# A change to a kernel

A Trainium2 kernel in raw Bass. Each change is traced through the code before it is run; then its result is given, and at the end why.

## The inputs

From the reference program:

~~~python
D_MODEL = 1024
BATCH = 1
SEQ = 512
DEPTH = 1
HGRN_KDIM = 128
HGRN_VDIM = 128
HGRN_HEADS = D_MODEL // HGRN_KDIM
HGRN_WIDTH = HGRN_HEADS * HGRN_KDIM
GLA_CHUNK = 64
SG_CHUNK = 128
SG_GROUP_CH = 128
SG_GROUPS = D_MODEL // SG_GROUP_CH
SG_WIDTH = SG_GROUPS * SG_GROUP_CH
IN_SPLITS = (HGRN_WIDTH, HGRN_WIDTH, HGRN_WIDTH, HGRN_WIDTH, HGRN_WIDTH,
             SG_WIDTH, SG_WIDTH, SG_WIDTH, D_MODEL, D_MODEL)
IN_WIDTH = 5 * HGRN_WIDTH + 3 * SG_WIDTH + 2 * D_MODEL
RMS_EPS = 1e-6
LN_EPS = 1e-5
LB_FLOOR = 1e-20
DEPTH_2 = 2
GRID_W = 64
CTX_LEN = 256
N_MIXERS = 2
BLK = 128
WINDOW = 128
ROPE_BASE = 10000.0
EPS = 1e-6
NEG_INF = -1e30
A_HEADS = 16
A_KV_HEADS = 4
A_GROUP = A_HEADS // A_KV_HEADS
A_HEAD_DIM = 64
A_WIDTH = A_HEADS * A_HEAD_DIM
A_KV_WIDTH = A_KV_HEADS * A_HEAD_DIM
A_IN = A_WIDTH + 2 * A_KV_WIDTH + A_WIDTH
B_HEADS = 16
B_NOPE = 64
B_ROPE = 32
B_V = 64
B_Q_RANK = 256
B_KV_RANK = 128
B_WIDTH = B_HEADS * B_V
_drawn_inputs = setup_inputs
def setup_inputs(seed=0):
    out = dict(first_inputs(seed))
    for name, value in second_inputs(seed + 1).items():
        if name != "x":
            out[name + "_2"] = value
    return out
def setup_inputs(seed=0):
    import zlib
    import numpy as np
    out = dict(_drawn_inputs(seed))
    spreads = {}
    factors = {'gnorm_w': 3.68,
     'ln_w': 5.623,
     'ln_b': 8.0,
     'b_s': 3.073,
     'norm_g_0_2': 8.0,
     'ada_b_0_2': 3.962,
     'a_sinks_0_2': 8.0,
     'norm_g_1_2': 8.0,
     'ada_b_1_2': 5.299,
     'b_q_norm_1_2': 8.0,
     'b_kv_norm_1_2': 8.0}
    for name, (base, spread) in spreads.items():
        noise = np.random.default_rng([zlib.crc32(name.encode()), seed]).standard_normal(out[name].shape)
        drawn = base * np.exp(spread * noise) if base else spread * noise
        out[name] = __import__('jax').numpy.asarray(drawn.astype(out[name].dtype))
    for name, factor in factors.items():
        out[name] = (out[name] * factor).astype(out[name].dtype)
    return out
~~~

## The kernel

This version passes the check below. Parts that the changes do not touch are left out, as marked.

~~~python
import concourse.bass as bass
from concourse import mybir
from contextlib import ExitStack
F32 = mybir.dt.float32
F32R = mybir.dt.float32r
U8 = mybir.dt.uint8
ACT = mybir.ActivationFunctionType
ALU = mybir.AluOpType
AX = mybir.AxisListType
P = 128
D = 1024
KT = D // P
S = 512
NT = S // P
C = 256
HEADS = 8
PAIRS = HEADS // 2
GCH = 8
STRIP = 256
RMS_EPS = 1e-6
LN_EPS = 1e-5
LB_FLOOR = 1e-20
# ... lines 23 to 28 left out
A_HEADS, A_KV, A_HD, A_GROUP = 16, 4, 64, 4
B_HEADS, B_NOPE, B_ROPE, B_V, B_QR, B_KVR = 16, 64, 32, 64, 256, 128
B_QK = B_NOPE + B_ROPE
ALL = C + S
NC = C // P
BLK = 128
NEG_INF = -1e30
EPS = 1e-6
class Phase:
    def __init__(self, before, iters, strips, counted=True):
# ... lines 39 to 44 left out
        self.t0 = before.t0 + before.iters * before.per if before else 0
# ... lines 46 to 60 left out
def block_kernel(nc, t):
    ctx = ExitStack()
    with ctx:
# ... lines 64 to 74 left out
        raw = at("raw", [P, 2, 2048], F32, r_raw)
# ... lines 76 to 113 left out
        wsT = at("wsT", [P, GCH, P], F32, r_s + 16 * KB)
        r_masks = region(7 * P)
        ident = at("ident", [P, P], F32, region(512))
# ... lines 117 to 127 left out
        xcT = at("xcT", [P, KT, C], F32, r_s + 8 * KB)
# ... lines 129 to 139 left out
        A_QUADS = A_KV * (NC + NT)
# ... lines 141 to 185 left out
        x_st = at("x_st", [P, 3, NT, 2], F32, r_masks + 0)
        c_st = at("c_st", [P, 3, NC], F32, r_masks + 96)
        e_st = at("e_st", [P, 3, NT + NC], F32, r_masks + 128)
        q_st = at("q_st", [P, 3, NT], F32, r_masks + 224)
        kv_st = at("kv_st", [P, 3, NT + NC], F32, r_masks + 288)
# ... lines 191 to 194 left out
        f_inv = at("f_inv", [P, 3, NT], F32, region(64))
        x_again = at("x_again", [P, NT, D], F32, r_s)
        x1T = xT
        ones = at("ones", [P, P], F32, region(512))
        masks = at("masks", [P, 7, P], U8, r_masks)
        masks_f = at("masks_f", [P, 7, P], F32, r_ya)
        vec_rows = at("vec_rows", [P, P], F32, r_tmp)
        vec = at("vec", [P, P], F32, region(512))
        ROW, rows = {}, 0
# ... lines 204 to 210 left out
        def cols(name):
            a, n = ROW[name]
            return vec[:, a:a + n]
        lb_raw = at("lb_raw", [P, 2, HEADS], F32, region(64))
        lb_exp = at("lb_exp", [P, 2, HEADS], F32, region(64))
        lb_sum = at("lb_sum", [P, 2, HEADS], F32, region(64))
        lb_soft = at("lb_soft", [P, 2, HEADS], F32, region(64))
        lb = at("lb", [P, 2, HEADS], F32, region(64))
        lb_floor = at("lb_floor", [P, 2, HEADS], F32, region(64))
        lb_rest = at("lb_rest", [P, 2, HEADS], F32, region(64))
        ada = at("ada", [P, 96], F32, region(384))
        c_sig = at("c_sig", [P, 2, KT], F32, region(64))
        r_gms = region(64)
        g_ms = at("g_ms", [P, 2, 2 * NT], F32, r_gms)
        x0_st = at("x0_st", [P, 3, NT], F32, r_gms)
        c_raw = cols("c_2").tensor[:, ROW["c_2"][0]:ROW["c_2"][0] + 16].rearrange("p (o k) -> p o k", o=2)
        cT = at("cT", [P, 2 * KT + 32], F32, region(192))
# ... lines 228 to 230 left out
        pick2 = at("pick2", [P, 2], F32, region(32))
        v_stat = at("v_stat", [P, NT, 2], F32, r_mv)
        v_rstd = at("v_rstd", [P, NT], F32, r_mv + 32)
        ln_rows = at("ln_rows", [P, P], F32, r_tmp + 512)
# ... lines 235 to 237 left out
        ps = ctx.enter_context(nc.psum_tensor("ps", [P, 8, S], F32))
        def sem(name):
            return ctx.enter_context(nc.semaphore(name))
# ... lines 241 to 248 left out
        s_czero = sem("s_czero")
        s_free = sem("s_free")
        s_sig = sem("s_sig")
        s_pre = sem("s_pre")
        s_const = sem("s_const")
        s_ones = sem("s_ones")
        s_vt = sem("s_vt")
        s_setup = sem("s_setup")
# ... lines 257 to 262 stand in the diff
        s_xe = sem("s_xe")
        s_sq = sem("s_sq")
# ... lines 265 to 283 left out
        s_wst = sem("s_wst")
# ... lines 285 to 304 left out
        s_ct = sem("s_ct")
        s_ctx = sem("s_ctx")
        s_csq = sem("s_csq")
        s_cinv = sem("s_cinv")
# ... lines 309 to 313 left out
        s_xinv = sem("s_xinv")
# ... lines 315 to 319 left out
        s_einv = sem("s_einv")
# ... lines 321 to 324 left out
        s_qinv = sem("s_qinv")
# ... lines 326 to 329 left out
        s_kvinv = sem("s_kvinv")
# ... lines 331 to 349 left out
        s_apv = sem("s_apv")
# ... lines 351 to 381 left out
        s_finv = sem("s_finv")
# ... lines 383 to 386 left out
        s_dve = sem("s_dve")
# ... lines 388 to 405 left out
        b_in = Phase(a_out, 1, ("cq", "kv"))
        b_g = Phase(b_in, 2, ("g", "g"))
        b_v = Phase(b_g, 1, ("v", "v"), counted=False)
        b_up = Phase(b_v, B_HEADS // 4, ("up", "up"), counted=False)
        b_out = Phase(b_up, 2, ("o", "o"))
        b_out.n0 -= B_HEADS // 2
        def quad_blocks(i):
            return list(range(NC)) + (list(range(max(i - 1, NC), min(i + 2, NC + NT))) if i >= NC else [])
        QUADS = [(g, i) for g in range(A_KV) for i in range(NC + NT)]
        BLOCKS = [[(g, b) for b in quad_blocks(i)] for g, i in QUADS]
        FIRST = [sum(len(b) for b in BLOCKS[:x]) for x in range(A_QUADS + 1)]
        def key_parts(k, i):
            n, lo = P * len(quad_blocks(i)), max(i - 1, NC) * P
            if i < NC or lo == C:
# ... lines 420 to 424 left out
        def k_of(a, slot, n=STRIP):
            return a[:, slot, 0:KT * n].rearrange("p (k n) -> p k n", k=KT)
        @block.sync
        def _(sp):
            sp.dma_start(ident[:, :], t["ident"]).then_inc(s_const, 16)
# ... lines 430 to 442 stand in the diff
                    kinds = (tuple(ph.strips[s - 2:s]) if s >= 2 else
                             tuple(ph.strips[-2:] if not (isinstance(it, int) and it == 0) else ph.last)[s:] + tuple(ph.strips[:s]))
                    splits = sum(k != "ada" for k in kinds)
                    if kinds[0] == "ada":
                        sp.wait_ge(s_ada, ph.a(it, s) - (2 - splits) + 1)
                    else:
                        sp.wait_ge(s_lo, ph.k(it, s) - splits + 1)
                for dst, part in src:
                    sp.dma_start(dst, part).then_inc(s_raw[s % 2], 16 * (2 // len(src)))
            def heads_it(it, s0=0):
                for s, kind in list(enumerate(HEAD_STRIPS))[s0:]:
                    c = heads.a(it, s) * STRIP if kind == "ada" else it * STRIP + IN[kind]
                    if not isinstance(it, int):
                        c = sp.snap(c)
                    src = (ada0 if kind == "ada" else w_in)[:, :, bass.ds(c, STRIP)]
                    load(heads, it, s, [(k_of(raw, s % 2), src)])
            sp.dma_start(wsT[:, :, :], t["w_s"][0, :, :, :].rearrange("g t s -> t g s")).then_inc(s_ws, 16)
            sp.dma_start(masks_f[:, :, :], t["masks"].rearrange("l p s -> p l s")).then_inc(s_mskf, 16)
            heads_it(0, 1)
            sp.dma_start(bs_all[:, :, :].rearrange("p g t -> p (g t)"), t["b_s"].rearrange("o g t -> o (g t)").partition_broadcast(P)).then_inc(s_lnp, 16)
            with sp.Fori(1, PAIRS) as it:
# ... lines 464 to 496 left out
            sp.dma_start(c_tok[:, :, :], t["ctx_2"][0, :, :].rearrange("(n p) d -> p n d", p=P)).then_inc(s_in2, 16)
            sp.wait_ge(s_xt, 2 * KT)
            sp.dma_start(cos_a[:, :], t["cos_a"]).then_inc(s_taba, 16)
            sp.dma_start(sin_a[:, :], t["sin_a"]).then_inc(s_taba, 16)
            sp.dma_start(sink8[:, :], t["a_sinks_0_2"].partition_broadcast(P)).then_inc(s_taba, 16)
            def cols_of(w, c, n=STRIP):
                return w.rearrange("(k p) n -> p k n", p=P)[:, :, c:c + n]
            def plain(ph, w, c0):
                for it in range(ph.iters):
                    for s in range(2):
                        load(ph, it, s, [(k_of(raw, s % 2), cols_of(w, c0 + (2 * it + s) * STRIP))])
            plain(a_q, t["a_w_in_0_2"], 0)
            plain(a_kv, t["a_w_in_0_2"], A_HEADS * A_HD)
            plain(a_g, t["a_w_in_0_2"], A_HEADS * A_HD + 2 * A_KV * A_HD)
            sp.wait_ge(s_free, a_g.t0)
            sp.dma_start(mask_a[:, :], t["mask_a"]).then_inc(s_mska, 16)
            def out_strip(n):
                load(a_out, n // 2, n % 2, [(k_of(raw, n % 2), cols_of(t["a_w_o_0_2"], n * STRIP))])
            for n in range(3):
                out_strip(n)
            for g in range(1, A_KV):
                for half in range(2):
                    low, up_ = slice(half * A_HD, (half + 1) * A_HD), slice((1 - half) * A_HD, (2 - half) * A_HD)
# ... lines 520 to 535 stand in the diff
            for m in range(B_HEADS // 2):
                if m >= 2:
                    sp.wait_ge(s_lo, b_up.k0 + m - 1)
                src = uq[:, :, 2 * m * B_QK:(2 * m + 2) * B_QK].rearrange("p k (h c) -> p k h c", h=2)
                dst = raw[:, m % 2, UP:UP + 4 * P].rearrange("p (k h c) -> p k h c", k=2, h=2)
                for h in range(2):
                    sp.dma_start(dst[:, :, h, 0:B_QK], src[:, :, h, :]).then_inc(s_rup[m % 2], 16)
                    sp.dma_start(dst[:, :, h, B_QK:P], src[:, :, h, B_NOPE:B_QK]).then_inc(s_rup[m % 2], 16)
                sp.dma_start(raw[:, m % 2, UP + 4 * P:UP + 6 * P], t["b_w_ukv_1_2"][:, 2 * m * P:(2 * m + 2) * P]).then_inc(s_rup[m % 2], 16)
            plain(b_out, t["b_w_o_1_2"], 0)
            for n in range(NT):
                for h in range(2):
                    sp.wait_ge(s_fe[h], n + 1)
                    sp.dma_start(t["out"][0, n * P:(n + 1) * P, h * S:(h + 1) * S], out_tok[:, n, h * S:(h + 1) * S]).then_inc(s_out, 16)
            sp.wait_ge(s_out, 32 * NT)
        @block.scalar
        def _(act):
            def hi(ph, it, s, used=None, c=slice(0, 2 * D)):
                act.wait_ge(s_raw[s % 2], 16 * ph.n(it, s) + 32 - 16 * (s % 2))
                done = ph.t(it, s) - 2
                if used:
                    act.wait_ge(*used)
# ... lines 558 to 563 stand in the diff
            for n in range(NT):
                act.wait_ge(s_x[n], 16)
# ... lines 566 to 571 stand in the diff
                nc.scalar.activation(x_tok[:, n, :], x_tok[:, n, :], ACT.Copy, scale=x0_st[:, 2, n:n + 1]).then_inc(s_xsa, 1)
            act.wait_ge(s_raw[0], 32)
            for n in range(2):
                hi_half(n)
            act.wait_ge(s_vec, 1)
# ... lines 577 to 587 stand in the diff
            def ada_out(ph, it, s, bank):
                act.wait_ge(s_adasum, ph.a(it, s) + 1)
                nc.scalar.activation(ada[:, bass.ds(4 * ph.a(it, s), 4)], ps[:, bank, STRIP:STRIP + 4],
                                     ACT.Copy).then_inc(s_adaev, 1)
            def head_tiles(it, first):
                sig = 13 * it
                for s, kind in enumerate(HEAD_STRIPS):
                    if kind == "ada":
                        if first and s == 3:
                            act.wait_ge(s_wsum, 1)
                            nc.scalar.activation(ws_sum[:, :, :].rearrange("p g s -> p (g s)"), ps[:, 4:6, :].rearrange("p a s -> p (a s)"),
                                                 ACT.Copy).then_inc(s_wsum, 1)
# ... lines 600 to 602 left out
                    if x + 1 < NSPLIT_H:
                        hi(heads, it, heads.split[x + 1])
                    else:
                        hi(heads, it + 1, 0)
                    for j in range(2):
                        tt = 2 * x + j
                        if not first:
# ... lines 610 to 612 left out
                        if kind != "i" and not (first and s == 0):
                            act.wait_ge(s_free, heads.t(it, s) + j - 1)
                        if kind == "v":
                            nc.scalar.activation(a, bank, ACT.Square).then_inc(s_sig, 1)
                            act.wait_ge(s_pre, 2 * it + j + 1)
                            nc.scalar.activation(a, b, ACT.Sigmoid).then_inc(s_sig, 1)
                        elif kind in ("ff", "fb"):
                            nc.scalar.activation(a, bank, ACT.Sigmoid)
                            nc.scalar.activation(b, bank, ACT.Sigmoid, scale=-1.0).then_inc(s_sig, 1)
                        elif kind in ("q", "ga"):
# ... lines 623 to 628 stand in the diff
                    act.wait_ge(s_y, g + 1)
                    nc.scalar.activation(kf[:, :, :], kf_new[:, :, :], ACT.Copy)
                    nc.scalar.activation(kb[:, :, :], kb_new[:, :, :], ACT.Copy).then_inc(s_kcopy, 1)
                    act.wait_ge(s_gla, 13 * g + 1)
                    nc.scalar.activation(a_diag[:, :, :, :].rearrange("p h n s -> p (h n s)"),
                                         ps[:, 2:4, :].rearrange("p a s -> p (a s)"), ACT.Copy).then_inc(s_gcp_act, 1)
                if tt == 7:
                    act.wait_ge(s_gla, 13 * g + 9)
                    nc.scalar.activation(a_128[:, :, :, :].rearrange("p h n s -> p (h n s)"),
                                         ps[:, 2:4, :].rearrange("p a s -> p (a s)"), ACT.Copy).then_inc(s_gcp_act, 1)
                if tt == 8:
                    act.wait_ge(s_gla, 13 * g + 10)
                    nc.scalar.activation(a_256[:, :, :, :].rearrange("p h n s -> p (h n s)"),
                                         ps[:, 2:6, :].rearrange("p a s -> p (a s)"), ACT.Copy).then_inc(s_gcp_act, 1)
# ... lines 643 to 645 left out
                if tt == 10:
                    act.wait_ge(s_gms, g + 1)
                    nc.scalar.activation(g_ms[:, 0, :], g_ms[:, 1, :], ACT.Sqrt).then_inc(s_grs, 1)
                    act.wait_ge(s_grs, 2 * g + 1)
                    nc.scalar.activation(qb[:, :, :].rearrange("p h (n c) -> p (h n) c", c=P),
                                         g_ms[:, 0, :].unsqueeze(2).to_broadcast([P, 2 * NT, P]), ACT.Copy).then_inc(s_grs, 1)
# ... lines 652 to 690 left out
            def merge_act(it):
                for s, kind in enumerate(MERGE_STRIPS):
# ... lines 693 to 700 left out
                    if kind in ("ma", "mb"):
                        for j in range(2):
                            act.wait_ge(s_proj, merge.t(it, s) + j + 1)
                            act.wait_ge(s_free, merge.t(it, s) + j - 1)
                            nc.scalar.activation(tmp[:, x + j, :], ps[:, j, :], ACT.Sigmoid).then_inc(s_sigm, 1)
# ... lines 706 to 709 left out
            act.wait_ge(s_ybl, GCH)
            with act.Fori(0, merge.iters) as it:
                merge_act(it)
            act.wait_ge(s_proj, outs.t0)
            for k in range(KT):
                act.wait_ge(s_m, k // 2 + 1)
                nc.scalar.activation(h_hi[:, k, :], merged[:, k, :], ACT.Copy).then_inc(s_mh, 1)
            act.wait_ge(s_yal, KT)
            for k in range(KT):
                act.wait_ge(s_xt, KT + k + 1)
                nc.scalar.activation(xT[:, k, :], ps[:, 2 + k % 4, :], ACT.Copy).then_inc(s_xe, 1)
# ... lines 721 to 733 stand in the diff
                shift = ada[:, 48 * layer + 2 * k + o:48 * layer + 2 * k + o + 1]
                src, scale = tmp[:, 2 + i % 2, 0:n], mods[:, o, k:k + 1]
# ... lines 736 to 741 left out
            def x_square(k):
                act.wait_ge(s_free, outs.t0 + k + 1)
# ... lines 744 to 751 left out
            act.wait_ge(s_cinv, 1)
            nc.scalar.activation(c_st[:, 2, :], c_st[:, 1, :], ACT.Sqrt).then_inc(s_croot, 1)
# ... lines 754 to 825 left out
            for x in range(A_QUADS + 1):
                even = [c for c in range(FIRST[x - 1], FIRST[x]) if c % 2 == 0] if x else []
                for h in range(A_GROUP):
                    if h != 1 and even:
                        a_even(even.pop(0))
                    if x < A_QUADS:
                        a_exp(x, h)
                if x < A_QUADS:
                    u = 4 * x
                    act.wait_ge(s_asum, x + 1)
                    nc.scalar.activation(e_sink[:, u:u + 4], e_sink[:, u:u + 4], ACT.Exp).then_inc(s_asink, 1)
                g, i = divmod(x, NC + NT)
# ... lines 838 to 842 left out
            act.wait_ge(s_atr, FIRST[A_QUADS])
            hi(a_out, 0, 1)
            def e_square(k):
                act.wait_ge(s_free, a_out.t0 + k + 1)
                if k >= 3:
                    act.wait_ge(s_esum, k - 2)
                nc.scalar.activation(tmp[:, k % 2, :] if k else e_sum[:, :], x1T[:, k, :], ACT.Square)
                nc.scalar.activation(e_csq[:, k % 2, :] if k else e_csum[:, :], xcT[:, k, :], ACT.Square).then_inc(s_esq, 1)
            e_square(0)
            hi(a_out, 1, 0)
            for k in range(1, 3):
                e_square(k)
            hi(a_out, 1, 1)
            for k in range(3, 5):
                e_square(k)
            hi(b_in, 0, 0)
            for k in range(5, KT):
                e_square(k)
            hi(b_in, 0, 1)
            act.wait_ge(s_einv, 1)
            nc.scalar.activation(e_st[:, 2, :], e_st[:, 1, :], ACT.Sqrt).then_inc(s_eroot, 1)
            for k in range(KT):
                mod_hi(2 * KT + k, k, S, h_hi[:, k, :], 1, 0)
            for j in range(2):
                act.wait_ge(s_free, b_in.t0 + j + 1)
                nc.scalar.activation(q_sq[:, j, :], cq[:, j, :], ACT.Square).then_inc(s_qsq, 1)
            for k in range(KT):
                if k == 2:
                    hi(b_g, 0, 0)
                mod_hi(3 * KT + k, k, C, hc_hi[:, k, :], 1, 1)
            act.wait_ge(s_qinv, 1)
            nc.scalar.activation(q_st[:, 2, :], q_st[:, 1, :], ACT.Sqrt).then_inc(s_qroot, 1)
            act.wait_ge(s_free, b_in.t0 + 3)
# ... lines 876 to 905 left out
            def b_copy(c):
# ... lines 907 to 909 left out
                nc.scalar.activation(pT_b[c % 4][:, :], ps[:, 4 + c % 2, :], ACT.Copy).then_inc(s_bcp, 1)
            def b_split(j):
                act.wait_ge(s_bout, 2 * j + 2)
                nc.scalar.activation(b_hi[:, j, :], g_lat[:, j, :], ACT.Copy).then_inc(s_boh, 1)
            up_hi(0)
            for nv in range(1, 2 * B_KEYS, 2):
                act.wait_ge(s_vp, nv + 1)
                nc.scalar.activation(vb[:, nv % B_KEYS, nv // B_KEYS * S:(nv // B_KEYS + 1) * S], ps[:, 1, :],
                                     ACT.Copy).then_inc(s_vba, 1)
                if nv == 1:
                    up_hi(1)
            for x in range(B_QUADS + 1):
# ... lines 922 to 929 left out
                    b_split((x - 3) // 2)
                if x >= B_QUADS - 3 and x < B_QUADS - 1:
# ... lines 932 to 940 stand in the diff
                        nc.scalar.activation(out_tok[:, n, 0:S], ps[:, 2 + n, :], ACT.Copy).then_inc(s_fcp, 1)
                act.wait_ge(s_free, b_out.t0 + k + 1)
# ... lines 943 to 945 left out
            act.wait_ge(s_finv, 1)
            nc.scalar.activation(f_inv[:, 2, :], f_inv[:, 1, :], ACT.Sqrt).then_inc(s_froot, 1)
            act.wait_ge(s_froot, 1)
            act.wait_ge(s_fcp, NT)
            for n in range(NT):
                half = out_tok[:, n, 0:S]
                nc.scalar.activation(half, half, ACT.Copy, scale=f_inv[:, 2, n:n + 1]).then_inc(s_fe[0], 1)
        @block.gpsimd
        def _(pool):
            def lo(ph, it, s, c=slice(0, 2 * D)):
                pool.wait_ge(s_hi, ph.k(it, s) + 1)
                nc.gpsimd.tensor_tensor(w_lo[:, ph.w(s), c], raw[:, s % 2, c], w_hi[:, ph.w(s), c].bitcast(F32),
                                        ALU.subtract).then_inc(s_lo, 1)
            nc.gpsimd.memset(cT[:, :], 0.0).then_inc(s_czero, 1)
            nc.gpsimd.memset(ones[:, :], 1.0).then_inc(s_ones, 1)
# ... lines 961 to 1089 left out
        def _(dve):
            v = nc.vector
            chain = {"n": 0}
            def link(ins):
                chain["n"] = chain["n"] + 1
                ins.then_inc(s_dve, 1)
                dve.wait_ge(s_dve, chain["n"])
            dve.sem_inc(s_y, 1)
            dve.wait_ge(s_sq, NT)
            link(v.tensor_scalar(x0_st[:, 1, :], x0_st[:, 0, :], 1.0 / D, RMS_EPS, ALU.mult, ALU.add))
            v.reciprocal(x0_st[:, 1, :], x0_st[:, 1, :]).then_inc(s_ms, 1)
            dve.wait_ge(s_rs, 1)
            for n in range(2):
                v.tensor_scalar(x_tok[:, n, :], x_tok[:, n, :], x0_st[:, 2, n:n + 1], None, ALU.mult).then_inc(s_xsd, 1)
            dve.wait_ge(s_vt, 1)
            v.tensor_copy(vec[:, 0:VROWS], ps[:, 7, 0:VROWS])
            v.tensor_copy(ln_cols[:, :], ps[:, 7, P:P + 2 * GCH]).then_inc(s_vec, 1)
            dve.wait_ge(s_vec, 1)
            for k in range(KT):
# ... lines 1109 to 1130 stand in the diff
                v.tensor_tensor(qf[:, :, :], q_new[:, :, :], f_f[:, :, :], ALU.mult)
                v.tensor_tensor(qb[:, :, :], q_new[:, :, :], f_b[:, :, :], ALU.mult).then_inc(s_gprep, 1)
            def gla_double(g, l):
                b = 2 ** (l - 1)
                n = 2 * S // (2 * b)
                if l == 1:
                    tots = [flat(f_f), flat(f_b)]
# ... lines 1138 to 1176 left out
            def head_tiles(it, first):
                g = it - 1
                sig = 12 * it
                for x, s in enumerate(heads.split):
                    kind = HEAD_STRIPS[s]
                    for j in range(2):
# ... lines 1183 to 1207 left out
                        elif kind == "v":
                            sig += 1
                            dve.wait_ge(s_sig, sig)
                            v.tensor_scalar(b, a, GELU_B, GELU_A, ALU.mult, ALU.add).then_inc(s_dve, 1)
# ... lines 1212 to 1225 left out
                        else:
                            sig += 1
                            d, f, k = (0, f_f, kf_new) if kind == "ff" else (1, f_b, kb_new)
                            dve.wait_ge(s_sig, sig)
# ... lines 1230 to 1246 stand in the diff
                if tt <= 7:
                    gla_double(g, tt + 1)
# ... lines 1249 to 1254 left out
            def combine(g):
# ... lines 1256 to 1261 left out
                dve.wait_ge(s_free, gates.t0 + 2 * g + 2)
# ... lines 1263 to 1371 left out
            def c_modulate(*tiles):
                modulate(0, tiles, xcT, C, ada_a, 1, ps[:, 3, 0:C], hc_lo, hc_hi)
            final_w = cols("final_norm_w")
            link(v.memset(fw2[:, KT:KT + 1], 1.0))
            link(v.tensor_tensor(fw2[:, 0:KT], final_w, final_w, ALU.mult))
            link(v.tensor_scalar(fw2[:, 0:KT], fw2[:, 0:KT], EPS, None, ALU.add))
            residual(range(2))
            dve.wait_ge(s_adaev, 24)
# ... lines 1380 to 1387 stand in the diff
            residual([3])
            x_sums(2)
            dve.wait_ge(s_ctx, KT)
# ... lines 1391 to 1398 left out
            residual([6])
            x_sums(5)
# ... lines 1401 to 1411 stand in the diff
                dve.wait_ge(s_xspread, 2)
                for k in tiles:
# ... lines 1414 to 1519 left out
            for k in range(KT):
                j = k % 2
                dve.wait_ge(s_proj, a_out.t0 + k + 1)
                v.scalar_tensor_tensor(x1T[:, k, :], ps[:, 2 * j, :], ada_a[:, 2, k, 0:1], x1T[:, k, :], ALU.mult, ALU.add)
                v.scalar_tensor_tensor(xcT[:, k, :], ps[:, 2 * j + 1, 0:C], ada_a[:, 2, k, 1:2], xcT[:, k, :],
                                       ALU.mult, ALU.add).then_inc(s_free, 1)
                if k >= 2:
# ... lines 1527 to 1535 stand in the diff
                dve.wait_ge(s_proj, b_in.t0 + j + 1)
# ... lines 1537 to 1545 stand in the diff
            dve.wait_ge(s_proj, b_in.t0 + 4)
            v.tensor_copy(kr[3 * 32:P, C:ALL], ps[3 * 32:P, 3, :])
            v.tensor_copy(kr[3 * 32:P, 0:C], ps[3 * 32:P, 1, 0:C]).then_inc(s_free, 1)
            dve.wait_ge(s_qspread, 1)
            for j in range(2):
                v.scalar_tensor_tensor(ps[:, 6 + j, :], cq[:, j, :], cols("b_q_norm_1_2")[:, j:j + 1], ps[:, 4, :],
                                       ALU.mult, ALU.mult).then_inc(s_mt, 1)
# ... lines 1553 to 1560 stand in the diff
                v.scalar_tensor_tensor(ps[:, 6, :], ckv[:, 0:S], w, ps[:, 4, :], ALU.mult, ALU.mult)
                v.scalar_tensor_tensor(ps[:, 7, 0:C], ckv[:, S:ALL], w, ps[:, 5, 0:C], ALU.mult, ALU.mult).then_inc(s_mt, 1)
            def kv_low():
                dve.wait_ge(s_mhi, 4 * KT + 3)
                v.tensor_tensor(ckv_lo[:, :], ps[:, 6:8, :].rearrange("p a s -> p (a s)")[:, 0:ALL], ckv_hi[:, :].bitcast(F32),
                                ALU.subtract).then_inc(s_mlo, 1)
# ... lines 1567 to 1569 left out
            for it in range(b_g.iters):
# ... lines 1571 to 1639 left out
            for k in range(KT):
                dve.wait_ge(s_proj, b_out.t0 + k + 1)
                v.scalar_tensor_tensor(x1T[:, k, :], ps[:, k % 2, :], ada_b[:, 2, k, 0:1], x1T[:, k, :],
                                       ALU.mult, ALU.add).then_inc(s_free, 1)
                dve.wait_ge(s_free, b_out.t0 + k + 1)
                v.tensor_scalar(f_g[:, k, :], x1T[:, k, :], cols("final_g_2")[:, k:k + 1], None, ALU.mult).then_inc(s_fg, 1)
                if 1 <= k < KT - 1:
                    dve.wait_ge(s_fsq, k + 1)
                    if k >= 2:
# ... lines 1649 to 1657 stand in the diff
                v.tensor_scalar(out_tok[:, n, S:2 * S], ps[:, (6, 7, 2, 3)[n], :], f_inv[:, 2, n:n + 1], None, ALU.mult).then_inc(s_fe[1], 1)
        @block.tensor
        def _(pe):
            mm = nc.tensor.matmul
            pe.wait_ge(s_const, N_CONST)
            nc.tensor.transpose(ps[:, 7, P:P + 2 * GCH], ln_rows[0:2 * GCH, :], ident[0:2 * GCH, 0:2 * GCH])
            nc.tensor.transpose(ps[:, 7, 0:VROWS], vec_rows[0:VROWS, :], ident[0:VROWS, 0:VROWS]).then_inc(s_vt, 1)
            for a in range(2):
                pe.wait_ge(s_xsd, a + 1)
                pe.wait_ge(s_xsa, a + 1)
                for k in range(KT):
                    if a == 0 and k == KT - 1:
                        pe.wait_ge(s_vec, 1)
                    for n in (a, 2 + a):
                        last = nc.tensor.transpose(ps[:, k, n * P:(n + 1) * P], x_tok[:, n, k * P:(k + 1) * P], ident[:, :])
                    if a:
                        last.then_inc(s_xt, 1)
            def turn_weights():
                pe.wait_ge(s_ws, 16)
                for g in range(GCH):
                    last = nc.tensor.transpose(ps[:, 4 + g // 4, g % 4 * P:(g % 4 + 1) * P], wsT[:, g, :], ident[:, :])
                last.then_inc(s_wst, 1)
# ... lines 1680 to 1696 left out
            def project(ph, it, s, j, tok, xh=h_hi, xl=h_lo, ready=None):
                pe.wait_ge(s_lo, ph.k(it, s) + 1)
                t0 = ph.t(it, s) + j
# ... lines 1700 to 2213 left out
def tables():
    import numpy as np
    i = np.arange(P)
    masks = np.zeros((7, P, P), np.float32)
    for l in range(7):
        b = 2 ** l
        masks[l] = (i[:, None] // (2 * b) == i[None, :] // (2 * b)) & (i[:, None] // b != i[None, :] // b)
    row, col = np.arange(S) // 64, np.arange(S) % 64
# ... lines 2222 to 2253 left out
~~~

## The check

Each version is built for the chip and then run in the instruction-level simulator with its race detector on. The run must end, and the outputs must be finite and agree with the reference within bounds. A version can fail by a data race, a semaphore race, a deadlock, NaN or inf, wrong values, a read of memory that it has not written, or a refusal by the build. The simulator fills memory that was never written with NaN and refuses most reads of bytes that still belong to an earlier tile.

## Change 1, to the kernel above

~~~diff
--- before.py
+++ after.py
@@ -257,6 +257,7 @@
         s_lbx = sem("s_lbx")
         s_x = [sem(f"s_xin{n}") for n in range(NT)]
         s_mskf = sem("s_mskf")
+        s_warm = sem("s_warm")
         s_hi0 = sem("s_hi0")
         s_lo0 = sem("s_lo0")
         s_xt = sem("s_xt")
@@ -430,13 +431,6 @@
             for n in range(NT):
                 sp.dma_start(x_tok[:, n, :], t["x"][0, n * P:(n + 1) * P, :]).then_inc(s_x[n], 16)
             sp.dma_start(k_of(raw, 0), w_in[:, :, IN[HEAD_STRIPS[0]]:IN[HEAD_STRIPS[0]] + STRIP]).then_inc(s_raw[0], 32)
-            for name, (a, n) in ROW.items():
-                flat = t[name]
-                while len(flat.shape) > 1:
-                    flat = flat.rearrange("a b c -> (a b c)" if len(flat.shape) == 3 else "a b -> (a b)")
-                sp.dma_start(vec_rows[a:a + n, :], flat.rearrange("(k p) -> k p", p=P)).then_inc(s_const, 16)
-            for n, name in enumerate(("ln_w", "ln_b")):
-                sp.dma_start(ln_rows[n * GCH:(n + 1) * GCH, :], t[name].rearrange("a b -> (a b)").rearrange("(k p) -> k p", p=P)).then_inc(s_const, 16)
             def load(ph, it, s, src):
                 n = ph.n(it, s)
                 if s >= 2 or ph.last or not (isinstance(it, int) and it == 0):
@@ -520,16 +514,16 @@
                     sp.wait_ge(s_aql, 2 * (g - 1) + half + 1)
                     dst = q_sk[g % 2][:, :, :].rearrange("p (m h) s -> p m h s", h=2)[up_, :, half, :]
                     sp.dma_start(dst.bitcast(F32), q_all[low, 2 * g:2 * g + 2, :]).then_inc(s_aqd, 16)
-            out_strip(3)
-            load(b_in, 0, 0, [(k_of(raw, 0), cols_of(t["b_w_in_1_2"], 0))])
-            load(b_in, 0, 1, [(k_of(raw, 1, B_KVR + B_ROPE), cols_of(t["b_w_in_1_2"], B_QR, B_KVR + B_ROPE))])
-            plain(b_g, t["b_w_in_1_2"], B_QR + B_KVR + B_ROPE)
-            sp.wait_ge(s_free, b_in.t0)
+            sp.wait_ge(s_apv, FIRST[A_QUADS])
             sp.dma_start(cos_b[0:B_QK, :], t["cos_b"]).then_inc(s_tabb, 16)
             sp.dma_start(sin_b[0:B_QK, :], t["sin_b"]).then_inc(s_tabb, 16)
             for n in range(4):
                 sp.dma_start(cos_b[B_QK + 8 * n:B_QK + 8 * n + 8, :],
                              t["sin_b"][B_NOPE + 8 * (n ^ 1):B_NOPE + 8 * (n ^ 1) + 8, :]).then_inc(s_tabb, 16)
+            out_strip(3)
+            load(b_in, 0, 0, [(k_of(raw, 0), cols_of(t["b_w_in_1_2"], 0))])
+            load(b_in, 0, 1, [(k_of(raw, 1, B_KVR + B_ROPE), cols_of(t["b_w_in_1_2"], B_QR, B_KVR + B_ROPE))])
+            plain(b_g, t["b_w_in_1_2"], B_QR + B_KVR + B_ROPE)
             for s in range(2):
                 load(b_v, 0, s, [(raw[:, s, 0:D], t["b_w_ukv_1_2"][:, s * D:(s + 1) * D])])
             uq = t["b_w_uq_1_2"].rearrange("(k p) n -> p k n", p=P)
@@ -558,6 +552,15 @@
                 elif not (isinstance(done, int) and done <= 0):
                     act.wait_ge(s_proj, done)
                 nc.scalar.activation(w_hi[:, ph.w(s), c], raw[:, s % 2, c], ACT.Copy).then_inc(s_hi, 1)
+            for name, (a, n) in ROW.items():
+                row = t[name]
+                while len(row.shape) > 1:
+                    row = row.rearrange("a b c -> (a b c)" if len(row.shape) == 3 else "a b -> (a b)")
+                act.dma_start(vec_rows[a:a + n, :], row.rearrange("(k p) -> k p", p=P)).then_inc(s_const, 16)
+            for n, name in enumerate(("ln_w", "ln_b")):
+                act.dma_start(ln_rows[n * GCH:(n + 1) * GCH, :], t[name].rearrange("a b -> (a b)").rearrange("(k p) -> k p", p=P)).then_inc(s_const, 16)
+            act.wait_ge(s_ones, 1)
+            nc.scalar.activation(x0_st[:, 2, :], ones[:, 0:NT], ACT.Sqrt).then_inc(s_warm, 1)
             def hi_half(n):
                 c = slice(n * D, (n + 1) * D)
                 nc.scalar.activation(w_hi[:, 0, c], raw[:, 0, c], ACT.Copy).then_inc((s_hi0, s_hi)[n], 1)
@@ -566,6 +569,7 @@
                 nc.scalar.activation(xT[:, 2 * n:2 * n + 2, :].rearrange("p a s -> p (a s)"), x_tok[:, n, :], ACT.Square,
                                      accum_out=x0_st[:, 0, n:n + 1]).then_inc(s_sq, 1)
             act.wait_ge(s_ms, 1)
+            act.wait_ge(s_warm, 1)
             nc.scalar.activation(x0_st[:, 2, :], x0_st[:, 1, :], ACT.Sqrt).then_inc(s_rs, 1)
             act.wait_ge(s_rs, 1)
             for n in range(2, NT):
@@ -577,11 +581,12 @@
             for k in range(KT):
                 act.wait_ge(s_xt, k + 1)
                 nc.scalar.activation(h_hi[:, k, :], ps[:, k, :], ACT.Copy, scale=cols("norm_w")[:, k:k + 1]).then_inc(s_hh, 1)
-            act.wait_ge(s_lbx, 1)
-            nc.scalar.activation(lb_exp[:, :, :], lb_raw[:, :, :], ACT.Exp).then_inc(s_lbx, 1)
-            act.wait_ge(s_wst, 1)
-            nc.scalar.activation(wsT[:, :, :].rearrange("p g s -> p (g s)"), ps[:, 4:6, :].rearrange("p a s -> p (a s)"), ACT.Copy).then_inc(s_wst, 1)
-            nc.scalar.activation(c_sig[:, :, :], c_raw, ACT.Sigmoid).then_inc(s_setup, 1)
+            def set_up():
+                act.wait_ge(s_wst, 1)
+                nc.scalar.activation(wsT[:, :, :].rearrange("p g s -> p (g s)"), ps[:, 4:6, :].rearrange("p a s -> p (a s)"), ACT.Copy).then_inc(s_wst, 1)
+                nc.scalar.activation(c_sig[:, :, :], c_raw, ACT.Sigmoid).then_inc(s_setup, 1)
+                act.wait_ge(s_lbx, 1)
+                nc.scalar.activation(lb_exp[:, :, :], lb_raw[:, :, :], ACT.Exp).then_inc(s_lbx, 1)
             def ada_part(ph, it, s, bank):
                 act.wait_ge(s_ada, ph.a(it, s) + 1)
                 nc.scalar.activation(ada_mid(ph, it, s)[:, :], ps[:, bank, 0:STRIP], ACT.Copy).then_inc(s_adasb, 1)
@@ -623,6 +628,8 @@
                             nc.scalar.activation(a, bank, ACT.Sigmoid).then_inc(s_sig, 1)
                         if j == 0 and s in (4, 7):
                             ada_out(heads, it, s - 1, 6 + heads.j(s - 1))
+                    if first and s == 0:
+                        set_up()
             def gla_act(g, tt):
                 if tt == 0:
                     act.wait_ge(s_ks, g + 1)
@@ -721,13 +728,13 @@
                 if k == 1:
                     hi(outs, 0, 1)
             hi(outs, 1, 0)
+            for k in range(KT):
+                act.wait_ge(s_ct, k + 1)
+                nc.scalar.activation(xcT[:, k, :], ps[:, 6 + k % 2, 0:C], ACT.Copy).then_inc(s_ctx, 1)
             act.wait_ge(s_in2, 16)
             for n in range(NC):
                 nc.scalar.activation(c_junk[:, :], c_tok[:, n, :], ACT.Square, accum_out=c_st[:, 0, n:n + 1]).then_inc(s_csq, 1)
                 act.wait_ge(s_csq, n + 1)
-            for k in range(KT):
-                act.wait_ge(s_ct, k + 1)
-                nc.scalar.activation(xcT[:, k, :], ps[:, 6 + k % 2, 0:C], ACT.Copy).then_inc(s_ctx, 1)
             def pair(k):
                 return tmp[:, 2 * (k % 2):2 * (k % 2) + 2, :].rearrange("p a s -> p (a s)")
             def mod_hi(i, k, n, high, layer, o):
@@ -932,9 +939,10 @@
                     n = x - (B_QUADS - 3)
                     hi(b_out, 0, n, (s_up, 6 * (7 + n)))
             b_split(KT - 1)
-            for n in range(2, 4):
-                hi(b_out, n // 2, n % 2)
+            nc.scalar.activation(f_inv[:, 2, :], f_inv[:, 0, :], ACT.Sqrt)
             for k in range(KT):
+                if k in (2, 4):
+                    hi(b_out, 1, k // 2 - 1)
                 if k == NT + 1:
                     act.wait_ge(s_ft, 1)
                     for n in range(NT):
@@ -1109,22 +1117,25 @@
                 dve.wait_ge(s_hh, k + 1)
                 v.scalar_tensor_tensor(h_lo[:, k, :], ps[:, k, :], cols("norm_w")[:, k:k + 1], h_hi[:, k, :].bitcast(F32),
                                        ALU.mult, ALU.subtract).then_inc(s_hl, 1)
-            dve.wait_ge(s_mskf, 16)
-            link(v.tensor_copy(masks[:, :, :], masks_f[:, :, :]))
-            lbs = cols("lower_bounds").rearrange("p (a k) -> p a k", a=2)
-            v.tensor_tensor(lb_raw[:, :, :], lbs, lbs, ALU.subtract).then_inc(s_lbx, 1)
-            dve.wait_ge(s_lbx, 2)
-            link(v.reciprocal(lb_sum[:, :, :], lb_exp[:, :, :]))
-            link(v.tensor_tensor(lb_soft[:, :, :], lb_exp[:, :, :], lb_sum[:, :, :], ALU.mult))
-            link(v.tensor_tensor(lb[:, :, :], lb_soft[:, :, :], lb_soft[:, :, :], ALU.subtract))
-            link(v.tensor_scalar(lb_floor[:, :, :], lb[:, :, :], LB_FLOOR, None, ALU.max))
-            link(v.tensor_scalar(lb_rest[:, :, :], lb[:, :, :], -1.0, 1.0, ALU.mult, ALU.add))
-            dve.wait_ge(s_setup, 1)
-            dve.wait_ge(s_czero, 1)
-            v.tensor_tensor(cT[:, 0:2 * KT].rearrange("p (k o) -> p o k", o=2), c_raw, c_sig[:, :, :],
-                            ALU.mult).then_inc(s_setup, 1)
-            pairs = ident[:, :].rearrange("p (q r) -> p r q", r=32)[:, 0:2, :]
-            v.tensor_reduce(pick2[:, :], pairs, AX.X, ALU.add).then_inc(s_setup, 1)
+            def set_up():
+                dve.wait_ge(s_mskf, 16)
+                link(v.tensor_copy(masks[:, :, :], masks_f[:, :, :]))
+                lbs = cols("lower_bounds").rearrange("p (a k) -> p a k", a=2)
+                v.tensor_tensor(lb_raw[:, :, :], lbs, lbs, ALU.subtract).then_inc(s_lbx, 1)
+                dve.wait_ge(s_lbx, 2)
+                link(v.reciprocal(lb_sum[:, :, :], lb_exp[:, :, :]))
+                link(v.tensor_tensor(lb_soft[:, :, :], lb_exp[:, :, :], lb_sum[:, :, :], ALU.mult))
+                link(v.tensor_tensor(lb[:, :, :], lb_soft[:, :, :], lb_soft[:, :, :], ALU.subtract))
+                link(v.tensor_scalar(lb_floor[:, :, :], lb[:, :, :], LB_FLOOR, None, ALU.max))
+                link(v.tensor_scalar(lb_rest[:, :, :], lb[:, :, :], -1.0, 1.0, ALU.mult, ALU.add))
+                dve.wait_ge(s_setup, 1)
+                dve.wait_ge(s_czero, 1)
+                v.tensor_tensor(cT[:, 0:2 * KT].rearrange("p (k o) -> p o k", o=2), c_raw, c_sig[:, :, :],
+                                ALU.mult).then_inc(s_setup, 1)
+                pairs = ident[:, :].rearrange("p (q r) -> p r q", r=32)[:, 0:2, :]
+                v.tensor_reduce(pick2[:, :], pairs, AX.X, ALU.add).then_inc(s_setup, 1)
+                base["n"] = chain["n"]
+            base = {}
             def flat(x):
                 return x[:, :, :].rearrange("p h s -> p (h s)")
             def gla_init(g):
@@ -1230,17 +1241,18 @@
                             col = bass.ds(2 * it + j, 1)
                             v.tensor_scalar(f[:, j, :], a, lb_rest[:, d, col], lb_floor[:, d, col], ALU.mult, ALU.add)
                             v.tensor_scalar(k[:, j, :], b, lb_rest[:, d, col], None, ALU.mult).then_inc(s_free, 1)
+                    if first and s == 0:
+                        set_up()
                     if kind == "fb":
                         dve.wait_ge(s_free, heads.t(it, s) + 2)
                         v.tensor_tensor(k_sum[:, :, :], kf_new[:, :, :], kb_new[:, :, :], ALU.add).then_inc(s_ks, 1)
                 assert isinstance(sig, int) is False or sig == 12 * it + 12, sig
-            base = chain["n"]
             def link_at(it, n):
-                dve.wait_ge(s_dve, 2 * it + base + (n + 1) // 2)
+                dve.wait_ge(s_dve, 2 * it + base["n"] + (n + 1) // 2)
             head_tiles(0, True)
             with dve.Fori(1, PAIRS) as it:
                 head_tiles(it, False)
-            chain["n"] = base + 2 * PAIRS
+            chain["n"] = base["n"] + 2 * PAIRS
             def gla_slot(g, tt):
                 if tt == 0:
                     gla_init(g)
@@ -1380,8 +1392,8 @@
             ada_a = modulation(0, "norm_g_0_2")
             link(v.tensor_tensor(mods[:, 0, :], mods[:, 0, :], final_w, ALU.mult))
             dve.wait_ge(s_csq, NC)
-            link(v.tensor_scalar(c_st[:, 1, :], c_st[:, 0, :], 1.0 / D, EPS, ALU.mult, ALU.add))
-            v.reciprocal(c_st[:, 1, :], c_st[:, 1, :]).then_inc(s_cinv, 1)
+            link(v.tensor_scalar(ps[:, 3, C:C + NC], c_st[:, 0, :], 1.0 / D, EPS, ALU.mult, ALU.add))
+            v.reciprocal(c_st[:, 1, :], ps[:, 3, C:C + NC]).then_inc(s_cinv, 1)
             residual([2])
             x_sums(0)
             x_sums(1)
@@ -1401,11 +1413,11 @@
             x_sums(6)
             residual([7])
             dve.wait_ge(s_xstat, 1)
-            flat_st = x_st[:, 0, :, :].rearrange("p n a -> p (n a)")
-            link(v.tensor_reduce(flat_st, ps[:, 2, 0:4 * NT].rearrange("p (a c) -> p c a", a=2), AX.X, ALU.add))
-            v.tensor_scalar(x_st[:, 1, :, 0], x_st[:, 0, :, 0], 1.0 / D, EPS * RMS_EPS, ALU.mult, ALU.add)
-            link(v.tensor_scalar(x_st[:, 1, :, 1], x_st[:, 0, :, 1], 1.0 / D, RMS_EPS, ALU.mult, ALU.add))
-            v.reciprocal(x_st[:, 1, :, :], x_st[:, 1, :, :]).then_inc(s_xinv, 1)
+            st = ps[:, 2, 4 * NT:6 * NT].rearrange("p (n a) -> p n a", a=2)
+            link(v.tensor_reduce(ps[:, 2, 4 * NT:6 * NT], ps[:, 2, 0:4 * NT].rearrange("p (a c) -> p c a", a=2), AX.X, ALU.add))
+            v.tensor_scalar(st[:, :, 0], st[:, :, 0], 1.0 / D, EPS * RMS_EPS, ALU.mult, ALU.add)
+            link(v.tensor_scalar(st[:, :, 1], st[:, :, 1], 1.0 / D, RMS_EPS, ALU.mult, ALU.add))
+            v.reciprocal(x_st[:, 1, :, :], st).then_inc(s_xinv, 1)
             dve.wait_ge(s_xspread, 1)
             modulate(KT, range(KT), x1T, S, ada_a, 0, ps[:, 4, :], h_lo, h_hi)
             def stream_norm(tiles):
@@ -1527,9 +1539,10 @@
                     e_sums(k - 1)
             ada_b = modulation(1, "norm_g_1_2")
             dve.wait_ge(s_estat, 1)
-            link(v.tensor_reduce(e_st[:, 0, :], ps[:, 5, 0:2 * (NT + NC)].rearrange("p (a c) -> p c a", a=2), AX.X, ALU.add))
-            link(v.tensor_scalar(e_st[:, 1, :], e_st[:, 0, :], 1.0 / D, EPS, ALU.mult, ALU.add))
-            v.reciprocal(e_st[:, 1, :], e_st[:, 1, :]).then_inc(s_einv, 1)
+            st = ps[:, 5, 2 * (NT + NC):3 * (NT + NC)]
+            link(v.tensor_reduce(st, ps[:, 5, 0:2 * (NT + NC)].rearrange("p (a c) -> p c a", a=2), AX.X, ALU.add))
+            link(v.tensor_scalar(st, st, 1.0 / D, EPS, ALU.mult, ALU.add))
+            v.reciprocal(e_st[:, 1, :], st).then_inc(s_einv, 1)
             dve.wait_ge(s_espread, 1)
             modulate(2 * KT, range(KT), x1T, S, ada_b, 0, ps[:, 4, :], h_lo, h_hi)
             for j in range(2):
@@ -1537,9 +1550,10 @@
                 v.tensor_copy(cq[:, j, :], ps[:, j, :]).then_inc(s_free, 1)
             modulate(3 * KT, range(KT), xcT, C, ada_b, 1, ps[:, 5, C:2 * C], hc_lo, hc_hi)
             dve.wait_ge(s_qstat, 1)
-            link(v.tensor_reduce(q_st[:, 0, :], ps[:, 4, 0:2 * NT].rearrange("p (a c) -> p c a", a=2), AX.X, ALU.add))
-            link(v.tensor_scalar(q_st[:, 1, :], q_st[:, 0, :], 1.0 / B_QR, EPS, ALU.mult, ALU.add))
-            v.reciprocal(q_st[:, 1, :], q_st[:, 1, :]).then_inc(s_qinv, 1)
+            st = ps[:, 4, 2 * NT:3 * NT]
+            link(v.tensor_reduce(st, ps[:, 4, 0:2 * NT].rearrange("p (a c) -> p c a", a=2), AX.X, ALU.add))
+            link(v.tensor_scalar(st, st, 1.0 / B_QR, EPS, ALU.mult, ALU.add))
+            v.reciprocal(q_st[:, 1, :], st).then_inc(s_qinv, 1)
             dve.wait_ge(s_proj, b_in.t0 + 3)
             v.tensor_copy(ckv[:, C:ALL], ps[:, 2, :])
             v.tensor_copy(ckv[:, 0:C], ps[:, 0, 0:C]).then_inc(s_free, 1)
@@ -1553,8 +1567,9 @@
             for j in range(2):
                 mod_lo(4 * KT + j, cq_lo[:, j, :], cq_hi[:, j, :], S)
             dve.wait_ge(s_kvstat, 1)
-            link(v.tensor_scalar(kv_st[:, 1, :], ps[:, 5, 0:NT + NC], 1.0 / B_KVR, EPS, ALU.mult, ALU.add))
-            v.reciprocal(kv_st[:, 1, :], kv_st[:, 1, :]).then_inc(s_kvinv, 1)
+            st = ps[:, 5, NT + NC:2 * (NT + NC)]
+            link(v.tensor_scalar(st, ps[:, 5, 0:NT + NC], 1.0 / B_KVR, EPS, ALU.mult, ALU.add))
+            v.reciprocal(kv_st[:, 1, :], st).then_inc(s_kvinv, 1)
             def kv_norm():
                 dve.wait_ge(s_kvspread, 1)
                 w = cols("b_kv_norm_1_2")[:, 0:1]
@@ -1649,9 +1664,10 @@
                         dve.wait_ge(s_fsum, k - 1)
                     v.tensor_tensor(f_sum[:, :], f_sum[:, :], tmp[:, k % 2, :], ALU.add).then_inc(s_fsum, 1)
             dve.wait_ge(s_fstat, 1)
-            link(v.tensor_reduce(f_inv[:, 0, :], ps[:, 4, 0:2 * NT].rearrange("p (a n) -> p n a", a=2), AX.X, ALU.add))
-            link(v.tensor_scalar(f_inv[:, 0, :], f_inv[:, 0, :], 1.0 / D, EPS, ALU.mult, ALU.add))
-            v.reciprocal(f_inv[:, 1, :], f_inv[:, 0, :]).then_inc(s_finv, 1)
+            st = ps[:, 4, 2 * NT:3 * NT]
+            link(v.tensor_reduce(st, ps[:, 4, 0:2 * NT].rearrange("p (a n) -> p n a", a=2), AX.X, ALU.add))
+            link(v.tensor_scalar(st, st, 1.0 / D, EPS, ALU.mult, ALU.add))
+            v.reciprocal(f_inv[:, 1, :], st).then_inc(s_finv, 1)
             dve.wait_ge(s_froot, 1)
             dve.wait_ge(s_ft, 2)
             for n in range(NT):
~~~

### Trace

1. The hunks, in order.
   - `s_warm` is a new semaphore.
   - The `vec_rows` and `ln_rows` DMAs leave the sync queue and are issued by the scalar engine, still on `s_const`.
   - The `cos_b` and `sin_b` DMAs move ahead of `out_strip(3)`, with `s_apv` in place of `s_free`.
   - The scalar engine gains a Sqrt from `ones` into `x0_st[:, 2, :]`, and a wait on `s_warm`.
   - The scalar setup (`wsT`, `c_sig`, `lb_exp`) moves into `set_up()`, called after strip 0 of the first head.
   - The `xcT` copies move before the `c_junk` squares.
   - Near the end the scalar engine gains a Sqrt from `f_inv[:, 0, :]` into `f_inv[:, 2, :]`, and two `hi(b_out, ...)` calls move into the k loop.
   - The vector setup becomes `set_up()`, and `base` becomes a dict.
   - Statistics scratch moves to PSUM: bank 3 columns 256:258, bank 2 columns 16:24, bank 5 columns 12:18, bank 4 columns 8:12, bank 5 columns 6:12, and bank 4 columns 8:12 for the final norm.

2. Does the constant count still reach `N_CONST`? The loops have the same lengths and each DMA still gives 16. The tensor engine waits for the whole total, so mixed completion order across two queues does not matter. The local name `row` shadows nothing printed. This closes.

3. First warm Sqrt: `act.wait_ge(s_ones, 1)` follows the pool's `memset(ones[:, :], 1.0).then_inc(s_ones, 1)`, so its four columns are written. The output `x0_st[:, 2, :]` is rewritten after `act.wait_ge(s_warm, 1)`. Its statistics neighbours are row 0, written by accum_out, and row 1, written by the vector engine. These bytes are disjoint, so this warm call has both its source and its overwrite ordered.

4. Setup order. Vector: `lb_raw` gives `s_lbx` 1, then a wait for 2, then `s_setup` 1. Scalar: `s_wst` 1, the `wsT` copy, `c_sig` (`s_setup` 1), wait `s_lbx` 1, `lb_exp` (`s_lbx` 2). Neither side waits for a later value from the other. The weight transpose precedes this by `s_wst`; the tensor side's place for that call is left out. The two `set_up()` calls both follow the strip-0 tiles, so each engine first handles the same two tiles.

5. Could `base["n"]` be read before it is set, or `s_dve` be advanced by a "v" tile before the links? That needs strip 0 to be "v". `HEAD_STRIPS` is left out. The scalar guard `kind != "i" and not (first and s == 0)` does not settle the kind. No printed line shows a fault. For ff/fb, `lb_rest` is read after strip 0 as long as strip 0 is another kind. After the loop `chain["n"] = base["n"] + 2 * PAIRS` keeps the old arithmetic, with two v increments per pair.

6. `cos_b` and its moved wait: `sp.wait_ge(s_apv, FIRST[A_QUADS])` waits for all the attention value products. The loads those products need, including `q_sk`, were issued before it, so no cycle appears. The address of `cos_b` is left out, so an overlap with a_out data cannot be judged.

7. The `xcT` copies: `s_ct` k+1 for k = 0, 3, 7 uses banks 6, 7, 7 in the same order as before. The squares still end with `s_csq` 2. Only the order on the scalar engine changed. The vector engine waits `s_csq` NC before the c statistic, which now comes after the copies. The tensor engine's `s_ct` work lies in left-out lines; nothing printed blocks.

8. PSUM scratch. Final norm: the partial sums occupy bank 4 columns 0:8 and the new scratch columns 8:12, reached after `s_fstat`. For e, 2 * 6 = 12 partials are followed by columns 12:18. For kv, columns 0:6 are followed by 6:12. For q, columns 0:8 are followed by 8:12. For x, columns 0:16 are followed by 16:24. For c, bank 3 columns 256:258 lie outside the spread columns 0:256. Elements are fp32, and each instruction has at most one PSUM input, which is legal for VectorE by the Trainium skill's PSUM page. Each chain is linked before its reciprocal reads. The x affine on column 0 is not linked itself, but the following op on the same in-order engine is linked, and its completion counter gates the reciprocal. Whether the tensor engine is in bank 3 during the c statistic lies in left-out lines.

9. The moved `hi` calls: k = 2 gives `hi(b_out, 1, 0)` and k = 4 gives `hi(b_out, 1, 1)`, the same as n = 2 and 3 before. `b_out` has tiles 0..7, two per strip. Strip (1,0) feeds tiles 4 and 5; before its split the scalar engine needs only tiles 0 and 1. Strip (1,1) feeds tiles 6 and 7; before its split tiles 0..3 are needed. There is no cycle.

10. Second warm Sqrt: `nc.scalar.activation(f_inv[:, 2, :], f_inv[:, 0, :], ACT.Sqrt)`. Who has written `f_inv[:, 0, :]` by then? The buffer is `at("f_inv", [P, 3, NT], F32, region(64))`, 48 bytes in a region of its own. The old writers were `v.tensor_reduce(f_inv[:, 0, :], ...)` and the tensor_scalar after it. Both came after `s_fstat`, so after all eight output tiles. The diff removes both: the reduce and the affine now go to `st = ps[:, 4, 2 * NT:3 * NT]`, and only `f_inv[:, 1, :]` is written by the reciprocal.

11. Could another write cover those bytes? The other printed uses of `f_inv` are rows 1 and 2: the reciprocal into row 1, the Sqrt from row 1 to row 2, and the scale reads of row 2. No memset of `f_inv` is printed, and no printed tensor is placed in that region. Even the old writers would be too late, since they depend on `s_fstat`, behind the squares issued after this Sqrt. So row 0, 4 values per partition, is read unwritten, and the memory fill is NaN. The contrast with step 3 is that the source there is `ones`, guarded by `s_ones`.

12. Does a later overwrite hide it? Row 2 is rewritten by the real Sqrt after `s_finv`, so the final output values would be right. The read of unwritten SBUF still happens on every schedule, and the check names that read as a failure.

13. Weighing: the certain fault is the Sqrt reading `f_inv[:, 0, :]`, which no printed line writes any more. The possible ones, the `cos_b` overlap and the bank 3 timing, rest on left-out lines. The forecast is that the run stops at that read of unwritten memory.

Verdict before the run: it reads memory that it has not written, or goes out of bounds (chance of passing: 8 in 100).

### Result

The version read memory that it had not written, or went out of bounds.

~~~text
RuntimeError: Attempt to read data for sbuf tensor f_inv_186 (id: 143) accessed memory that's uninitialized
~~~

## Trying a fix

Steps 10 and 11 found this fault: the message's `f_inv_186` is the tensor `f_inv`, and its uninitialized bytes are the 4 values per partition of row 0. The Sqrt needs a written source; `ones[:, 0:NT]`, as in step 3, supplies it.

~~~diff
--- before.py
+++ after.py
@@ -940,5 +940,5 @@
                     hi(b_out, 0, n, (s_up, 6 * (7 + n)))
             b_split(KT - 1)
-            nc.scalar.activation(f_inv[:, 2, :], f_inv[:, 0, :], ACT.Sqrt)
+            nc.scalar.activation(f_inv[:, 2, :], ones[:, 0:NT], ACT.Sqrt)
             for k in range(KT):
                 if k in (2, 4):
~~~

The scalar engine already waited for `s_ones`, so the new source is written and ordered. The early Sqrt still writes row 2; the real one overwrites it after `s_finv`, which follows later scalar squares. No count or space changes. A fault hidden after the final projection, such as in the bank 4 scratch or the moved splits, remains possible, but the old read lies late in the kernel, so a pass is likely. Chance of passing: 88 in 100.

The patched version passed the check.

The run confirms that the source was the only thing the check refused; the patched version was not run on a chip. The patch cures the read and gives up nothing: the early Sqrt stays and no wait is added. The forecast's order of the real Sqrt after later scalar squares rests partly on left-out lines, those that raise `s_fsq`. The bank 4 scratch and the moved splits passed only together with the rest.

## Why change 1 failed

The rule comes from the check: an activation's float32 read of SBUF that nothing has written, like this Sqrt's, is refused, even where the result is overwritten later. Before the change no printed Sqrt read `f_inv[:, 0, :]`. Its printed readers were vector instructions placed after the `tensor_reduce` that wrote the row, and the first link made them wait for that write.

For the chip (not run), the code points to the checker only. The stray result lands in row 2, and the real `ACT.Sqrt` from `f_inv[:, 1, :]` rewrites all of that row, behind `s_finv`, before any printed use as a scale. Both Sqrts are on ScalarE, whose queue the Trainium skill's PSUM page calls strict FIFO.

The trace in hindsight. The forecast was right, and by the true cause. Steps 10 and 11 decided it: they asked who writes the source row, saw that the diff removes its two writers, and noted that those would have been too late anyway. Step 12 correctly separated the refused read from the final values. Recounted: 3 x 4 x 4 = 48 bytes per partition, and eight `b_out` tiles. Steps 2, 4, 5, 6, 7 and 8 rested partly on left-out lines: `N_CONST`, `HEAD_STRIPS`, the address of `cos_b`, and the tensor engine's order. The failing run reports nothing on them. The patched version keeps those parts of the change and passed, so the simulator accepts them together.

To carry over. When a change adds an instruction, even one whose result is overwritten, or moves the writers of a buffer elsewhere, check that every source byte still read is written by some line, and that the write is ordered before the read.
